# A change to a kernel

A Trainium2 kernel in Tile. Each change is traced through the code before it is run; then its result is given, and at the end why.

## The reference

~~~python
import math
import jax, jax.numpy as jnp
from jax import lax
import numpy as np
D_MODEL = 1024
BATCH = 1
SEQ = 512
DEPTH = 1
CHUNK = 64
LEFT_CHUNKS = 8
BAND = LEFT_CHUNKS + 1
N_HEADS = 16
HEAD_DIM = 64
D_ATTN = N_HEADS * HEAD_DIM
MAX_REL = 128
D_RNN = D_MODEL
N_RG_BLOCKS = 16
RG_BLOCK = D_RNN // N_RG_BLOCKS
CONV_W = 4
RG_C = 8.0
D_FF = ((8 * D_MODEL // 3 + 255) // 256) * 256
IN_COLS = 3 * D_ATTN + 2 * D_RNN + 2 * D_MODEL
EPS = 1e-6
NEG_INF = -1e30
kernel_name = "hybrid_chunked_attn_rglru_gated_block"
def rmsnorm(x, g):
    xf = x.astype(jnp.float32)
    var = jnp.mean(xf * xf, axis=-1, keepdims=True)
    return (xf * lax.rsqrt(var + EPS) * g.astype(jnp.float32)).astype(x.dtype)
def rel_bias_band(table):
    i = jnp.arange(CHUNK)[:, None]
    m = jnp.arange(BAND * CHUNK)[None, :]
    dist = i - m + LEFT_CHUNKS * CHUNK
    idx = jnp.clip(dist, -MAX_REL, MAX_REL) + MAX_REL
    return table[:, idx]
def chunked_band_attention(q, k, v, rel_table):
    B, S, _ = q.shape
    nc = S // CHUNK
    q = q.reshape(B, nc, CHUNK, N_HEADS, HEAD_DIM)
    k = k.reshape(B, nc, CHUNK, N_HEADS, HEAD_DIM)
    v = v.reshape(B, nc, CHUNK, N_HEADS, HEAD_DIM)
    pad = jnp.zeros((B, LEFT_CHUNKS, CHUNK, N_HEADS, HEAD_DIM), k.dtype)
    kp = jnp.concatenate([pad, k], axis=1)
    vp = jnp.concatenate([pad, v], axis=1)
    kb = jnp.concatenate([kp[:, j:j + nc] for j in range(BAND)], axis=2)
    vb = jnp.concatenate([vp[:, j:j + nc] for j in range(BAND)], axis=2)
    scale = 1.0 / math.sqrt(HEAD_DIM)
    s = jnp.einsum('bnqhd,bnkhd->bhnqk', q, kb).astype(jnp.float32) * scale
    s = s + rel_bias_band(rel_table).astype(jnp.float32)[None, :, None, :, :]
    key_chunk = jnp.arange(nc)[:, None] - LEFT_CHUNKS + (jnp.arange(BAND * CHUNK)[None, :] // CHUNK)
    valid = key_chunk >= 0
    s = jnp.where(valid[None, None, :, None, :], s, NEG_INF)
    p = jax.nn.softmax(s, axis=-1).astype(v.dtype)
    o = jnp.einsum('bhnqk,bnkhd->bnqhd', p, vb)
    return o.reshape(B, S, D_ATTN)
def causal_depthwise_conv(x, w, b):
    S = x.shape[1]
    xp = jnp.pad(x, ((0, 0), (CONV_W - 1, 0), (0, 0)))
    y = sum(xp[:, j:j + S] * w[j] for j in range(CONV_W))
    return y + b
def rg_lru(x, w_r, b_r, w_i, b_i, lam):
    B, S, D = x.shape
    xb = x.reshape(B, S, N_RG_BLOCKS, RG_BLOCK)
    r = jax.nn.sigmoid(jnp.einsum('bsnd,nde->bsne', xb, w_r).reshape(B, S, D) + b_r)
    i = jax.nn.sigmoid(jnp.einsum('bsnd,nde->bsne', xb, w_i).reshape(B, S, D) + b_i)
    log_a = -RG_C * r.astype(jnp.float32) * jax.nn.softplus(-lam.astype(jnp.float32))
    a = jnp.exp(log_a)
    mult = jnp.sqrt(-jnp.expm1(2.0 * log_a))
    bx = mult * (i * x).astype(jnp.float32)
    def combine(left, right):
        a1, b1 = left
        a2, b2 = right
        return a1 * a2, a2 * b1 + b2
    _, h = lax.associative_scan(combine, (a, bx), axis=1)
    return h.astype(x.dtype)
def setup_inputs(seed: int = 0) -> dict:
    key = jax.random.key(seed)
    ks = jax.random.split(key, 20)
    L = DEPTH
    def nrm(k, shape, fan_in):
        return jax.random.normal(k, shape, jnp.float32) * (fan_in ** -0.5)
    x = jax.random.normal(ks[0], (BATCH, SEQ, D_MODEL), jnp.float32)
    norm_mix_g = 1.0 + 0.05 * jax.random.normal(ks[1], (L, D_MODEL), jnp.float32)
    w_in = nrm(ks[2], (L, D_MODEL, IN_COLS), D_MODEL)
    b_merge = 0.01 * jax.random.normal(ks[3], (L, 2 * D_MODEL), jnp.float32)
    rel_table = 0.5 * jax.random.normal(ks[4], (L, N_HEADS, 2 * MAX_REL + 1), jnp.float32)
    w_attn_out = nrm(ks[5], (L, D_ATTN, D_MODEL), D_ATTN)
    conv_w = nrm(ks[6], (L, CONV_W, D_RNN), CONV_W)
    conv_b = 0.01 * jax.random.normal(ks[7], (L, D_RNN), jnp.float32)
    w_rg_r = nrm(ks[8], (L, N_RG_BLOCKS, RG_BLOCK, RG_BLOCK), RG_BLOCK)
    b_rg_r = 0.01 * jax.random.normal(ks[9], (L, D_RNN), jnp.float32)
    w_rg_i = nrm(ks[10], (L, N_RG_BLOCKS, RG_BLOCK, RG_BLOCK), RG_BLOCK)
    b_rg_i = 0.01 * jax.random.normal(ks[11], (L, D_RNN), jnp.float32)
    u = jax.random.uniform(ks[12], (L, D_RNN), jnp.float32, 0.9, 0.999)
    a0 = u ** (1.0 / RG_C)
    rg_lambda = jnp.log(a0) - jnp.log1p(-a0)
    w_rnn_out = nrm(ks[13], (L, D_RNN, D_MODEL), D_RNN)
    w_o = nrm(ks[14], (L, D_MODEL, D_MODEL), D_MODEL)
    norm_ffn_g = 1.0 + 0.05 * jax.random.normal(ks[15], (L, D_MODEL), jnp.float32)
    w_ffn_in = nrm(ks[16], (L, D_MODEL, 2 * D_FF), D_MODEL)
    w_ffn_out = nrm(ks[17], (L, D_FF, D_MODEL), D_FF)
    final_norm_g = 1.0 + 0.05 * jax.random.normal(ks[18], (D_MODEL,), jnp.float32)
    return {"x": x, "norm_mix_g": norm_mix_g, "w_in": w_in, "b_merge": b_merge,
            "rel_table": rel_table, "w_attn_out": w_attn_out, "conv_w": conv_w,
            "conv_b": conv_b, "w_rg_r": w_rg_r, "b_rg_r": b_rg_r, "w_rg_i": w_rg_i,
            "b_rg_i": b_rg_i, "rg_lambda": rg_lambda, "w_rnn_out": w_rnn_out, "w_o": w_o,
            "norm_ffn_g": norm_ffn_g, "w_ffn_in": w_ffn_in, "w_ffn_out": w_ffn_out,
            "final_norm_g": final_norm_g}
def reference(x, norm_mix_g, w_in, b_merge, rel_table, w_attn_out, conv_w, conv_b,
              w_rg_r, b_rg_r, w_rg_i, b_rg_i, rg_lambda, w_rnn_out, w_o,
              norm_ffn_g, w_ffn_in, w_ffn_out, final_norm_g):
    h = x
    splits = [D_ATTN, 2 * D_ATTN, 3 * D_ATTN, 3 * D_ATTN + D_RNN,
              3 * D_ATTN + 2 * D_RNN, 3 * D_ATTN + 2 * D_RNN + D_MODEL]
    for l in range(DEPTH):
        xn = rmsnorm(h, norm_mix_g[l])
        u = jnp.einsum('bsd,de->bse', xn, w_in[l])
        q, k, v, xr, gr, ga, gb = jnp.split(u, splits, axis=-1)
        ya = chunked_band_attention(q, k, v, rel_table[l]) @ w_attn_out[l]
        xc = causal_depthwise_conv(xr, conv_w[l], conv_b[l])
        hr = rg_lru(xc, w_rg_r[l], b_rg_r[l], w_rg_i[l], b_rg_i[l], rg_lambda[l])
        yb = (hr * jax.nn.gelu(gr)) @ w_rnn_out[l]
        gates = jax.nn.sigmoid(jnp.concatenate([ga, gb], axis=-1) + b_merge[l])
        g_a, g_b = jnp.split(gates, 2, axis=-1)
        h = h + (g_a * ya + g_b * yb) @ w_o[l]
        hn = rmsnorm(h, norm_ffn_g[l])
        gu = hn @ w_ffn_in[l]
        g, up = jnp.split(gu, 2, axis=-1)
        h = h + (jax.nn.silu(g) * up) @ w_ffn_out[l]
    return rmsnorm(h, final_norm_g)
_drawn_inputs = setup_inputs
def setup_inputs(seed=0):
    import zlib
    import numpy as np
    out = dict(_drawn_inputs(seed))
    spreads = {}
    factors = {'norm_mix_g': 2.9,
     'b_merge': 25.827,
     'conv_b': 3.199,
     'b_rg_r': 38.212,
     'b_rg_i': 34.542,
     'norm_ffn_g': 4.39}
    for name, (base, spread) in spreads.items():
        noise = np.random.default_rng([zlib.crc32(name.encode()), seed]).standard_normal(out[name].shape)
        drawn = base * np.exp(spread * noise) if base else spread * noise
        out[name] = __import__('jax').numpy.asarray(drawn.astype(out[name].dtype))
    for name, factor in factors.items():
        out[name] = (out[name] * factor).astype(out[name].dtype)
    return out
~~~

## The kernel

This version passes the check below. Parts that the changes do not touch are left out, as marked.

~~~python
from contextlib import ExitStack
import concourse.bass as bass
import concourse.tile as tile
from concourse import mybir
from concourse._compat import with_exitstack
from concourse.masks import make_identity
F32 = mybir.dt.float32
F32R = mybir.dt.float32r
AF = mybir.ActivationFunctionType
ALU = mybir.AluOpType
PSUM = bass.MemoryType.PSUM
P = 128
D = 1024
S = 512
KT = D // P
# ... lines 16 to 19 left out
FT = DFF // P
MAXREL = 128
EPS = 1e-6
NEG = -1e30
GELU_C = 0.7978845608028654
GELU_A = 0.044715
C_Q, C_K, C_V, C_XR, C_GR, C_GA, C_GB = (i * D for i in range(7))
V_CW, V_CB, V_BR, V_BI, V_LAM, V_BM, V_GF = 0, 32, 40, 48, 56, 64, 80
# ... lines 28 to 33 stand in the diff
                 w_attn_out, conv_w, conv_b, w_rg_r, b_rg_r, w_rg_i, b_rg_i, rg_lambda,
                 w_rnn_out, w_o, norm_ffn_g, w_ffn_in, w_ffn_out, final_norm_g, out):
    nc = tc.nc
    pe, dve, act, pool, sp = nc.tensor, nc.vector, nc.scalar, nc.gpsimd, nc.sync
    def pool_of(name, bufs=1, side="left"):
        return tc.tile_pool(name=name, bufs=bufs, side=side, reuse_waits="tile")
    def opened(name, bufs=1, side="left"):
# ... lines 41 to 46 left out
    wp = ctx.enter_context(pool_of("wp", 2))
    tg_ = ctx.enter_context(pool_of("tg", 2))
# ... lines 49 to 55 left out
    dr = ctx.enter_context(tc.tile_pool(name="dr", bufs=1, space=bass.MemoryType.DRAM))
    def f(ap):
        return ap.bitcast(F32)
# ... lines 59 to 64 left out
    def split(hi, lo, src):
        act.activation(hi, src, AF.Copy)
        dve.tensor_sub(lo, src, f(hi))
    def split_pair(o, src):
        split(o[:, 0], o[:, 1], src)
    def cols(src, col, width=CW):
        return (src, col, width)
    chunks = []
    index = {}
    def plan(name, *parts, rows=0, kts=KT):
        index[name] = len(chunks)
        chunks.append((name, parts, rows, kts))
# ... lines 77 to 85 left out
    v_kinds = ("w11", "t1", "t2", "w22", "t3", "w21", "t4")
# ... lines 87 to 90 left out
    for kind in v_kinds:
# ... lines 92 to 96 left out
    for j in range(0, KT, 2):
        plan(f"ya{j}", cols(w_attn_out, j * P))
    o_kinds = ("w11", "w21", "t1", "t2", "w22", "t3", "t4")
    for kind in o_kinds:
        plan(f"o_{kind}")
    f_units = [f"f{w}{n}" for n in range(3) for w in "gu"]
    f_first = ("w11", "w21", "t4", "t1", "t2", "w22", "t3")
    for unit in f_units:
        for kind in f_first if unit == f_units[0] else v_kinds:
            plan(f"{unit}_{kind}")
    plain, paired = list(range(N_PLAIN)), list(range(N_PLAIN, FT // 2))
    def plan_out(cc, i):
        plan(f"fo{cc}_{i}", cols(w_ffn_out, cc * S, S), rows=2 * i * P, kts=2)
    def plan_block(kind, i):
        plan(f"{kind}_{i}", rows=2 * i * P)
# ... lines 112 to 115 left out
    for i in paired:
        plan_block("t12", i)
    for kind in ("t3b", "t4"):
        for i in paired:
# ... lines 120 to 123 left out
    whole, every = slice(0, CW), slice(0, S)
    raws = {}
    extra = {}
    def load(name, k):
        _, parts, rows, kts = chunks[index[name]]
        wide = sum(width for *_, width in parts)
        n = min(4 * CW // wide, kts - k)
        at = rows + k * P
        raw = out_raw_home(name) if name[:2] == "fo" else wp.tile([P, n, wide], F32, tag="raw", bufs=3, name=f"raw_{name}_{k}")
        to = 0
        for src, col, width in parts:
            sp.dma_start(out=raw[:, :, to:to + width],
                         in_=src[at:at + n * P, col:col + width].rearrange("(k p) e -> p k e", p=P))
            to += width
        raws[name, k] = raw
# ... lines 139 to 143 left out
    def out_raw_home(name):
        n = raw_count[0] = raw_count[0] + (out_room[0] is not None)
        pl, bufs = (out_room[0], 2) if n % 5 in (2, 4) else (wp, 3)
        return pl.tile([P, 2, S], F32, tag="raw", bufs=bufs, name=f"raw_{name}")
    def out_home(name):
        n = out_count[0] = out_count[0] + 1
        pl, bufs = (wp, 4) if n % 7 in (1, 2, 3, 4) else (out_room[0], 3)
        return pl.tile([P, 2, 2, S], F32R, tag="whl", bufs=bufs, name=f"whl_{name}")
    lows = []
    def high_first(hi, lo, src):
        act.activation(hi, src, AF.Copy)
        lows.append(lambda: dve.tensor_sub(lo, src, f(hi)))
# ... lines 156 to 188 stand in the diff
        if kind == "t4":
            hl = spare[0].tile([P, 2, S], F32R, tag="act", bufs=13, name=f"whl_{name}")
        else:
            hl = out_home(name)
        if kind == "t4":
# ... lines 194 to 208 stand in the diff
            high_first(hl[:, 0], hl[:, 1], raw)
            return lambda part, k, at=every: hl[:, part, at]
        low_parts()
        high_first(hl[:, 0], hl[:, 1], raw[:])
        return lambda part, k, at=every: hl[:, part, k, at]
    v_t1, v_t2 = [], []
    def v_raw(kind, kh, half, u):
        raw = wp.tile([P, 2, S], F32, tag="raw", bufs=3, name=f"raw_v_{kind}_{kh}{half}{u}")
        at = kh * S + u * CW
        for n, gr in enumerate(v_groups[half]):
            sp.dma_start(out=raw[:, :, n * CW:(n + 1) * CW],
                         in_=w_in[at:at + CW, C_V + gr * CW:C_V + (gr + 1) * CW].rearrange("(k p) e -> p k e", p=P))
        return raw[:]
    def v_weight_sums(u):
        b11, b12, b22 = v_raw("t", 0, 0, u), v_raw("t", 0, 1, u), v_raw("t", 1, 1, u)
        t1, t2 = (aw.tile([P, 2, S], F32, tag="v", bufs=4, name=f"v_t{n}_{u}")[:] for n in (1, 2))
        dve.tensor_sub(t1, b12, b11)
        dve.tensor_sub(t2, b22, t1)
        v_t1.append(t1)
        v_t2.append(t2)
    def v_weights(kind):
        hl = [wp.tile([P, 2, 2, S], F32R, tag="whl", bufs=4, name=f"whl_v_{kind}_{u}") for u in range(2)]
        for u in range(2):
            if kind == "t1":
                src = v_t1[u]
            elif kind in ("t2", "t4"):
                src = v_t2[u]
            elif kind == "t3":
                src = v_raw(kind, 0, 0, u)
                tc.keep_in_program_order(dve.tensor_sub(src, v_t2[u], src))
            else:
                src = v_raw(kind, int(kind[1]) - 1, int(kind[2]) - 1, u)
                if kind == "w21":
# ... lines 242 to 244 left out
    kept_sums = {(w, n): dr.tile([2, P, D], F32, name=f"{w}_t{n}") for w, n in (("o", 1), ("o", 2), ("f", 1), ("f", 2), ("f", 3))}
    kept_parts = {(w, n): dr.tile([2, P, 2 * D], F32, name=f"{w}_hl{n}") for w, n in (("o", 3), ("o", 4), ("f", 4))}
    def kept_block(dst, w, kh, half, u):
        at = kh * S + u * CW
        sp.dma_start(out=dst, in_={"o": w_o, "f": w_ffn_in}[w][at:at + CW, half * S:half * S + S].rearrange("(k p) e -> p k e", p=P))
    def sums_kept(pl, w, u):
        tiles = [pl.tile([P, 2, S], F32R, tag=f"b{n}", name=f"{w}_b{n}_{u}")[:] for n in range(4)]
        b11, b12, b21, b22 = (f(b) for b in tiles)
        for n, b in enumerate((b11, b12, b21, b22)):
            kept_block(b, w, n // 2, n % 2, u)
        tc.keep_in_program_order(dve.tensor_sub(b12, b12, b11))
# ... lines 256 to 258 left out
        for n, b in ((1, b12), (2, b22), (3, b11)):
            if (w, n) in kept_sums:
                sp.dma_start(out=kept_sums[w, n][u], in_=b.rearrange("p k e -> p (k e)"))
        for n, hi, lo in ((3, tiles[1], tiles[0]), (4, tiles[3], tiles[2])):
            if (w, n) not in kept_parts:
                continue
            act.activation(hi, f(lo), AF.Copy)
            dve.tensor_sub(lo, f(lo), f(hi))
            for part, o in enumerate((hi, lo)):
                sp.dma_start(out=kept_parts[w, n][u][:, part * D:(part + 1) * D], in_=f(o).rearrange("p k e -> p (k e)"))
    o_room = []
    def kept_weights(w, kind):
        if (w, kind) == ("f", "t4"):
            hl = [[sums_room.tile([P, 2, S], F32R, tag=f"t{1 + u}{part}", bufs=1, name=f"whl_f_t4_{u}{part}") for part in range(2)]
                  for u in range(2)]
            for u in range(2):
                for part in range(2):
                    ins = sp.dma_start(out=f(hl[u][part][:]).rearrange("p k e -> p (k e)"), in_=kept_parts[w, 4][u][:, part * D:(part + 1) * D])
                    if u == part == 0:
                        tc.keep_in_program_order(ins)
            return lambda part, k: hl[k // 2][part][:, k % 2]
        pl, bufs = (o_room[0], 2) if w == "o" and kind in ("w11", "t2", "t4") else (wp, 4)
        hl = [pl.tile([P, 2, 2, S], F32R, tag="whl", bufs=bufs, name=f"whl_{w}_{kind}_{u}") for u in range(2)]
        for u in range(2):
            if kind[0] == "t" and (w, int(kind[1])) in kept_parts:
                sp.dma_start(out=f(hl[u][:]).rearrange("p a k e -> p (a k e)"), in_=kept_parts[w, int(kind[1])][u])
                continue
            raw = wp.tile([P, 2, S], F32, tag="raw", bufs=3, name=f"raw_{w}_{kind}_{u}")
            if kind[0] == "w":
                kept_block(raw[:], w, int(kind[1]) - 1, int(kind[2]) - 1, u)
            else:
                sp.dma_start(out=raw[:].rearrange("p k e -> p (k e)"), in_=kept_sums[w, int(kind[1])][u])
            split(hl[u][:, 0], hl[u][:, 1], raw[:])
# ... lines 292 to 295 left out
    def f_raw(unit, kind, kh, side, u):
        wide = f_side(unit)
        f_loads[0] += 1
        pl, bufs = (room[0], 1) if f_loads[0] % 4 == 0 and room else (wp, 3)
        raw = pl.tile([P, 2, S], F32, tag="raw", bufs=bufs, name=f"raw_{unit}_{kind}_{kh}{side}{u}")
        at, col = kh * S + u * CW, "gu".index(unit[1]) * DFF + int(unit[2]) * 2 * S + side * wide
        sp.dma_start(out=raw[:, :, 0:wide], in_=w_ffn_in[at:at + CW, col:col + wide].rearrange("(k p) e -> p k e", p=P))
# ... lines 303 to 332 left out
    def prefetch(n):
        while len(made) < min(n, len(chunks), index.get(barrier[0], len(chunks))):
            name, parts, rows, kts = chunks[len(made)]
# ... lines 336 to 347 left out
            tiles = []
            wide = sum(width for *_, width in parts)
            step = 4 * CW // wide
            for k in range(0, kts, step):
# ... lines 352 to 360 left out
                raw = raws.pop((name, k))
# ... lines 362 to 370 left out
    def project(o, whl, c, xs, lo=0, hi=S):
# ... lines 372 to 378 left out
        sp.dma_start(out=xt[t][:], in_=x[t * P:(t + 1) * P, :])
    idle = tg_.tile([P, S], mybir.dt.bfloat16, tag="tg", name="idle")
    dve.memset(idle[:], 0.0)
    busy = ps.tile([P, S], F32, tag="mm", bufs=4, name="busy")
    for _ in range(16):
# ... lines 384 to 395 left out
        sp.dma_start(out=xt[t][:], in_=x[t * P:(t + 1) * P, :])
# ... lines 397 to 400 left out
        sp.dma_start(out=wrg_raw[0:64, :, n, :], in_=pairs[0])
        sp.dma_start(out=wrg_raw[64:128, :, 1 - n, :], in_=pairs[1])
    vr = nm.tile([NV, P], F32, name="vr")
    pool.dma_start(out=vr[V_CW:V_CW + 32, :], in_=conv_w.rearrange("w (t p) -> (w t) p", p=P))
    for at, vec, n in ((V_CB, conv_b, 8), (V_BR, b_rg_r, 8), (V_LAM, rg_lambda, 8), (V_BM, b_merge, 16),
                       (V_GF, norm_ffn_g, 8)):
# ... lines 407 to 418 left out
    def norm_half(pl, src, ssq, g, dst, half, name, whole_of, then=None, between=None, order=(0, 2, 4, 6), banks=None):
# ... lines 420 to 512 left out
    def scaled_rows(half, i, xs, rs, at, eng=None):
# ... lines 514 to 540 left out
    def chunk_in_parts(name):
        tiles = [wp.tile([P, 2, 4, CW], F32R, tag="whl", bufs=4, name=f"whl_{name}_{k}") for k in (0, 4)]
        def part(k, n, eng):
# ... lines 544 to 546 left out
            hi, lo, src = tiles[k // 4][:, 0, at], tiles[k // 4][:, 1, at], raws[name, k - k % 4][:, at]
# ... lines 548 to 565 left out
    def gate_weights():
        raw = wrg_raw[:].rearrange("p t a e -> p t (a e)")
# ... lines 568 to 609 left out
        sp.dma_start(out=b[:], in_=band)
# ... lines 611 to 614 left out
    ob_stack, obp = opened("ob", 1)
# ... lines 616 to 654 left out
    def rnn_gates(j, xc, pos, g):
        gates = []
        for n in range(2):
            gt = rw.tile([P, S], F32, tag=f"gt{n}", bufs=(2, 3)[n], name=f"gt{j}_{n}")
            for blk, po in enumerate(pos):
# ... lines 660 to 662 left out
            gates.append(gt)
        tr, ti = gates
        if j % 2 == 0:
            u_pairs.append(rw.tile([P, 2, S], F32, tag="u", bufs=2, name=f"u{j}"))
# ... lines 667 to 669 left out
        dve.scalar_tensor_tensor(u, tr[:], 1.0, u, ALU.add, ALU.mult)
        a = rw.tile([P, S], F32, tag="a", bufs=3, name=f"a{j}")
        pool.tensor_scalar(a[:], u, -1.0, 1.0, ALU.mult, ALU.add)
        dve.scalar_tensor_tensor(u, u, 2.0, u, ALU.subtract, ALU.mult)
        dve.scalar_tensor_tensor(ti[:], ti[:], 1.0, xc[:], ALU.add, ALU.mult)
        return j, u, a, ti, g
    def rnn_scan(j, u, a, ti, g):
        dve.scalar_tensor_tensor(ti[:], ti[:], 0.5, u, ALU.mult, ALU.mult)
        dve.tensor_tensor_scan(u, a[:], ti[:], 0.0, ALU.mult, ALU.add)
        dve.scalar_tensor_tensor(u, u, 0.5, g[:], ALU.mult, ALU.mult)
        if j % 2 == 0:
            rnn_pairs.append(rnp.tile([P, 2, 2, S], F32R, tag="big", bufs=4, name=f"rnn{j}"))
# ... lines 682 to 688 left out
    def gates_of(j):
        pos = [rnn_gate_products(j + c, conv[j + c][1], ("s", "mm")[c]) for c in range(2)]
        for c in range(2):
            xc, _, g = conv.pop(j + c)
            held.append(rnn_gates(j + c, xc, pos[c], g))
        act.activation(u_pairs[-1][:], u_pairs[-1][:], AF.Sqrt, scale=-1.0)
        while held:
            rnn.append(rnn_scan(*held.pop(0)))
# ... lines 697 to 715 left out
        po = tile_of(f"g{'ab'[w]}{j - j % 2}", j % 2, "t" if j < 2 and w == 0 else "mm")
        act.activation((ta, zB)[w][j], po[:], AF.Tanh, bias=hb[:, 16 + 8 * w + j:17 + 8 * w + j], scale=0.5)
    conv = {}
    with tc.manual_schedule(engines={mybir.EngineType.Activation, mybir.EngineType.DVE}):
        po = [tile_of("xr0", c, ahead=0) for c in range(2)]
        xc = [conv_in(0, po[0])]
        conv_taps(0, po[0], xc[0])
        prefetch(index["ga0"] + 1)
        xc.append(conv_in(1, po[1]))
        xch = [conv_out(0, xc[0])]
        conv_taps(1, po[1], xc[1])
        po = [tile_of("gr0", c, ahead=0) for c in range(2)]
        g = [gelu_in(0, po[0])]
        xch.append(conv_out(1, xc[1]))
        g.append(gelu_in(1, po[1]))
        prefetch(index["gb0"] + 1)
# ... lines 732 to 734 left out
    for j in range(0, KT, 2):
# ... lines 736 to 740 left out
                po = tile_of(f"gr{j}", c, "t")
                conv[j + c] += (rnn_gelu(j + c, po),)
        if j:
            gates_of(j)
        for w in range(j // 4, 2):
            for c in range(2):
# ... lines 747 to 756 stand in the diff
        return ap.rearrange("p (b i) -> p b i", i=P)
    def backwards(ap):
        return blocks(ap)[:, :, ::-1]
    def halves(e):
        own, other = slice(e * HD, e * HD + HD), slice(HD - e * HD, 2 * HD - e * HD)
        return own, other
# ... lines 763 to 766 left out
        po = mm_tile(f"po_q{pr}")
# ... lines 768 to 775 left out
    def k_tile(pr):
        po = mm_tile(f"po_k{pr}")
        project(po, weights(f"qk{pr}"), 1, xnT)
        kh = qk_pool(pr).tile([P, 2, S], F32R, tag="qk", bufs=3, name=f"kh{pr}")
        kl = qk_pool(pr).tile([P, 2, S], F32R, tag="qk", bufs=3, name=f"kl{pr}")
        for e in range(2):
            own, other = halves(e)
            act.activation(kh[own, e], po[own, :], AF.Copy)
            dve.tensor_sub(kl[own, e], po[own, :], f(kh[own, e]))
            act.activation(kh[other, e], po[own, :], AF.Copy)
            pool.tensor_copy(kl[other, e], kl[own, e])
        qk[pr] += [kh, kl]
    q_tile(0)
    k_tile(0)
    sums_kept(obp, "f", 1)
# ... lines 791 to 796 left out
    def x_block(half, kh, part):
        return xn_all[:, 4 * kh:4 * kh + 4, part, half * 256:half * 256 + 256]
    def x_sums():
        s, s3 = (zp.tile([P, 4, 256], F32, tag="late", bufs=2, name=f"v_s{n}")[:] for n in (1, 3))
        out = {}
        def parted(key, src):
            pl, tag = (aw, "v") if key == "s4" else (aw2, "pt")
            hi, lo = (pl.tile([P, 4, 256], F32R, tag=tag, bufs=4, name=f"v_{key}{n}") for n in "hl")
            split(hi[:], lo[:], src)
            out[key] = hi, lo
        def chain(dst, first_, *rest):
            (op, one, two) = first_
            tc.keep_in_program_order(op(dst, one, two))
            for op, one in rest:
                op(dst, dst, one)
        add, sub = dve.tensor_add, dve.tensor_sub
        chain(s, (add, x_block(1, 0, 0), x_block(1, 1, 0)), (add, x_block(1, 0, 1)), (add, x_block(1, 1, 1)))
# ... lines 814 to 816 left out
        chain(s3, (sub, x_block(0, 0, 0), x_block(1, 0, 0)), (add, x_block(0, 0, 1)), (sub, x_block(1, 0, 1)))
        chain(s, (sub, x_block(0, 1, 0), s), (add, x_block(0, 1, 1)))
        return out, parted, s, s3
    def v_pairs(gr, half):
        if gr in v_groups[0]:
            o = aw.tile([P, 2, S], F32R, tag="v", bufs=4, name=f"v{gr}_{half}")[:]
        elif gr == v_groups[1][0]:
# ... lines 824 to 829 left out
    def v_all(sums):
# ... lines 831 to 833 left out
        def product(banks, kind, rows, start):
            w = weights(f"v_{kind}")
            for a in range(2):
                for k in range(4):
                    if isinstance(rows, str):
                        hi, lo = (o[:, k, a * P:(a + 1) * P] for o in out[rows])
                    else:
                        hi, lo = (x_block(*rows, part)[:, k, a * P:(a + 1) * P] for part in range(2))
                    mm3(banks[a][:], hi, lo, w(0, k), w(1, k), start and k == 0, k == 3, parts=True)
# ... lines 843 to 845 left out
        def given(half, side, src):
            for a in range(2):
                for n, gr in enumerate(v_groups[side]):
# ... lines 849 to 858 left out
        v_big.append(rnp.tile([P, 2, 2, S], F32R, tag="big", bufs=4, name="v_big"))
# ... lines 860 to 871 left out
        product(y_, "w21", (0, 1), True)
        summed(x1, y_, 0, 0)
        product(x_, "t4", (1, 1), False)
# ... lines 875 to 877 left out
    def scores(h):
        pr, e = divmod(h, 2)
        q, kh, kl = qk[pr]
# ... lines 881 to 887 left out
        def products(qb):
# ... lines 889 to 891 left out
            pe.matmul(sc, qs, kh[:, e, 0:w], start=True, stop=False, skip_group_check=qb < 2)
            pe.matmul(sc, qs, kl[:, e, 0:w], start=False, stop=True, skip_group_check=qb < 2)
        products(0)
        for qb in range(NT):
# ... lines 896 to 898 left out
            dve.tensor_tensor_reduce(prob[qb][:], scs[qb][:, 0:w], bias[:, S - w:S], -1.0, 3e38, ALU.add, ALU.min, nmax[:, qb:qb + 1])
# ... lines 900 to 905 left out
    def transposed(h, prob):
        pp = [aw2.tile([P, 2, S], F32R, tag="pt", bufs=4, name=f"pp{h}_{i}") for i in range(3)]
        for i, kbs in enumerate(((0,), (1,), (2, 3))):
# ... lines 909 to 919 left out
    def weigh(h, pp):
        pr, e = divmod(h, 2)
        own, other = halves(e)
        if e == 0:
            oacc.append(tg_.tile([P, S], F32, tag="tg", name=f"oacc{pr}"))
        acc = oacc[pr]
        po = mm_tile(f"o{h}")
        for kb in range(NT):
            i, lo, n = ((0, 0, 512), (1, 0, 384), (2, 0, 256), (2, 256, 128))[kb]
            st = vs[pr // 2][kb][:, pr % 2, 2 * e:2 * e + 2].rearrange("p a d -> p (a d)")
            for part in range(2):
                pe.matmul(po[:, S - n:S], st, pp[i][:, part, lo:lo + n], start=kb == 0 and part == 0, stop=kb == NT - 1 and part == 1)
        act.activation(acc[own, :], po[other, :], AF.Copy)
        dve.tensor_add(acc[own, :], po[own, :], acc[own, :])
        if e == 1:
            if pr % 2 == 0:
                aT_pairs.append(rnp.tile([P, 2, 2, S], F32R, tag="big", bufs=4, name=f"aT{pr}"))
            o = aT_pairs[-1][:, pr % 2]
            split(blocks(o[:, 0]), blocks(o[:, 1]), backwards(acc[:]))
            aT.append(o)
# ... lines 940 to 949 left out
    for j in range(KT):
        if j in (4, 6):
            probs[j // 2 - 2] = scores(j // 2 - 2)
        po = mm_tile(f"po_yb{j}")
# ... lines 954 to 956 left out
        dve.scalar_tensor_tensor(zB[j], zB[j], 1.0, po[:], ALU.add, ALU.mult)
    with tc.manual_schedule(engines={mybir.EngineType.PE}):
        v_all(sums)
        for h in range(HEADS):
            pp = transposed(h, probs.pop(h))
            fill(h)
# ... lines 963 to 972 stand in the diff
    ow_stack, owp = opened("ow")
    barrier[0] = "fo0_3"
    m_all, mT = features(xnp, "xn", "mT")
    ms_all, msT = features(msp, "ms", "ms")
    o_room.append(owp)
    low_, high_ = slice(0, 256), slice(256, S)
    for j in range(KT):
# ... lines 980 to 985 stand in the diff
        if j < 4:
            s3 = tg_.tile([P, 256], F32, tag="tg", name=f"ms3_{j}")
            dve.tensor_sub(s3[:], ta[j][:, low_], ta[j][:, high_])
            split(msT[j][:, 0, high_], msT[j][:, 1, high_], s3[:])
        else:
# ... lines 991 to 1002 left out
    ht = [hp.tile([P, D], F32, name=f"h{t}") for t in range(NT)]
# ... lines 1004 to 1006 left out
    bl = {(kh, half): hnp.tile([P, 2, 4, 256], F32R, name=f"hn{kh}{half}") for kh, half in ((0, 0), (1, 0), (1, 1))}
# ... lines 1008 to 1016 left out
    def o_product(banks, kind, rows, start):
        w = weights(f"o_{kind}", 2)
        src, kh, half = m_rows[rows]
        for a in range(2):
            toks = slice(half * 256 + a * P, half * 256 + (a + 1) * P)
            for k in range(4):
                mm3(banks[a][:], src[:, 4 * kh + k, 0, toks], src[:, 4 * kh + k, 1, toks], w(0, k), w(1, k),
                    start and k == 0, k == 3, parts=True)
    def o_add(banks, half, cc, last=False):
        for a in range(2):
            t = 2 * half + a
            hs = ht[t][:, cc * S:(cc + 1) * S]
            ins = dve.scalar_tensor_tensor(hs, banks[a][:], 0.5, hs, ALU.mult, ALU.add)
            if half == a == cc == 0 and not last:
                tc.keep_in_program_order(ins)
            if last:
                junk = tg_.tile([P, S], F32, tag="tg", name=f"hj{t}_{cc}")
                act.activation(junk[:], hs, AF.Square, accum_out=q2[t][:, cc:cc + 1])
    def o_rows(half):
        for a in range(2):
            t = 2 * half + a
            q = cp.tile([P, 1], F32, tag="ssq", bufs=4, name=f"hsq{t}")
            dve.tensor_reduce(q[:], q2[t][:], mybir.AxisListType.X, ALU.add)
            hsq.append(q[:])
    ox, oz = ([mm_tile(f"o_{n}{a}") for a in range(2)] for n in "xz")
    oy = [mm_tile(f"o_y{a}", "t") for a in range(2)]
    def o_last_rows(jp):
        if jp == 4:
            o_product(ox, "t4", "x22", False)
# ... lines 1046 to 1049 left out
    o_product(ox, "w11", "x11", True)
    o_add(ox, 0, 0)
    o_product(oy, "w21", "x12", True)
    o_add(oy, 0, 0, True)
    o_product(oz, "t1", "s1", True)
    o_add(oz, 1, 1)
    tc.keep_in_program_order(act.activation(warm[:], eps_t[:], AF.Sqrt))
    o_product(ox, "t2", "s2", False)
    o_add(ox, 0, 1)
    o_product(oz, "w22", "s4", False)
    o_add(oz, 0, 1, True)
    o_rows(0)
    o_product(ox, "t3", "s3", False)
# ... lines 1063 to 1076 left out
    f_rows = {"w11": (0, 0), "w21": (1, 0), "t4": (1, 1), "t1": "s1", "t2": "s2", "w22": "s4", "t3": "s3"}
    def f_product(banks, unit, kind, start, ahead=1, of=(0, 1), ks=range(4)):
        w = weights(f"{unit}_{kind}", ahead)
        rows = f_rows[kind]
# ... lines 1081 to 1085 left out
    def f_banks(unit, name, tag="mm"):
# ... lines 1087 to 1093 left out
    def gated(unit, half, side, banks, keep=None):
        for a in range(2):
            o = sg[2 * half + a, side]
            if unit[1] == "g":
# ... lines 1098 to 1100 left out
                if unit == f_units[0] and half == side == a == 0:
                    tc.keep_in_program_order(ins)
            else:
                if keep:
                    dve.tensor_add(keep[a], banks[a], keep[a])
                (pool if keep and (unit != f_units[-1] or side) else dve).tensor_mul(o, o, keep[a] if keep else banks[a])
# ... lines 1107 to 1115 left out
    def turn(n=2):
        for _ in range(min(n, len(turns))):
            turns.pop(0)()
# ... lines 1119 to 1125 left out
    def first_products(jp):
        n = (4, 6, 0, 2).index(jp)
        if n:
            f_product(fy, "fg0", "w21", True, of=((n - 1) // 2,), ks=((0, 1), (2, 3))[(n - 1) % 2])
    def turned_in(jp):
        return fz if jp in (6, 2) else [mm_tile(f"pt_ffn1_{jp + j}", "s") for j in range(2)]
    f_product(fx, "fg0", "w11", True)
    kept(x1, fx)
    norm_half(x32p, ht, hsq, gf, hn_at, 1, "ffn", f_at, None, first_products, (4, 6, 0, 2), turned_in)
    f_product(fy, "fg0", "w21", True, of=(1,), ks=(2, 3))
    gated("fg0", 0, 0, fy, x1)
    def of_x(kh, half, i):
        return x32[2 * kh + i][:, :, half * 256:half * 256 + 256]
# ... lines 1139 to 1141 left out
    def x_sum(n, op, in0, in1):
        for i in range(2):
            ins = op(own_half(n, i), in0(i), in1(i))
            if i == 0 and n != "s1":
                tc.keep_in_program_order(ins)
            split(bt[n][:, 0, 2 * i:2 * i + 2], bt[n][:, 1, 2 * i:2 * i + 2], own_half(n, i))
    x_sum("s1", dve.tensor_add, lambda i: of_x(0, 1, i), lambda i: of_x(1, 1, i))
    f_product(fz, "fg0", "t4", True)
# ... lines 1150 to 1155 left out
    room.append(sc)
    fz = f_banks("fg0", "t", "t")
    f_product(fz, "fg0", "t1", True)
    kept(z1, fz)
    f_product(fx, "fg0", "t2", False)
    kept(x2, fx)
    f_product(fz, "fg0", "w22", False)
    gated("fg0", 0, 1, fz, x2)
    f_product(fx, "fg0", "t3", False)
# ... lines 1165 to 1167 left out
    def split_act(i):
        o = act2[i]
        if i == 0:
            hi = acp.tile([P, 2, S], F32R, tag="act", bufs=13, name=f"act_hi{i}")
        else:
            hi = sums_room.tile([P, 2, S], F32R, tag=("t10", "t11", "t20", "t21")[i - 1], bufs=1, name=f"act_hi{i}")
        lo = acp.tile([P, 2, S], F32R, tag="act", bufs=13, name=f"act_lo{i}")
        act.activation(hi[:], o[:], AF.Copy)
        (dve if i > 2 else pool).tensor_sub(lo[:], o[:], f(hi[:]))
# ... lines 1177 to 1184 stand in the diff
            sg = {(t, side): sc.tile([P, S], F32, tag="sg", bufs=8, name=f"sg{n}_{t}{side}")[:, 0:f_side(unit)]
                  for t in range(NT) for side in range(2)}
            fx = f_banks(unit, "x")
            fz = f_banks(unit, "z")
        else:
            fz = f_banks(unit, "z")
# ... lines 1191 to 1195 left out
        f_product(fx, unit, "w11", True)
        kept(x1, fx)
        spare_work("w11")
        turn()
        f_product(fz, unit, "t1", True)
        kept(z1, fz)
        spare_work("t1")
        turn()
        f_product(fx, unit, "t2", False)
        kept(x2, fx)
        spare_work("t2")
# ... lines 1207 to 1209 left out
        f_product(fz, unit, "w22", False)
        gated(unit, 0, 1, fz, x2)
        spare_work("w22")
# ... lines 1213 to 1215 left out
        f_product(fx, unit, "t3", False)
        gated(unit, 1, 1, fx, z1)
        fy = f_banks(unit, "y", "t")
        f_product(fy, unit, "w21", True)
        gated(unit, 0, 0, fy, x1)
        spare_work("w21")
        f_product(fx, unit, "t4", False, 2 if last else 1)
        gated(unit, 1, 0, fx)
        spare_work("t4")
# ... lines 1225 to 1232 left out
    def pair_tile(i, name):
        if spare_tags:
            return sums_room.tile([P, 2, 2, 256], F32R, tag=spare_tags.pop(), bufs=1, name=f"{name}{i}")
        return ohp[0].tile([P, 2, 2, 256], F32R, tag="act", bufs=PAIR_TILES, name=f"{name}{i}")
    def a_first(i):
        o, left[i] = act2[i], pair_tile(i, "left")
        split(left[i][:, :, 0], left[i][:, :, 1], o[:, :, 0:256])
    def a_sums(i):
# ... lines 1241 to 1250 stand in the diff
    def a_last(i):
        split(right_[i][:, 0, 0], right_[i][:, 0, 1], act2[i][:, 1, 256:])
    def out_pair(o, t, i, w, start=False, at=every):
        for c in range(2):
            toks = slice(t * P, (t + 1) * P)
            mm3(o, actT[2 * i + c][0][:, toks], actT[2 * i + c][1][:, toks], w(0, c, at), w(1, c, at),
                start and c == 0, False, parts=True)
# ... lines 1258 to 1266 stand in the diff
        junk = tg_.tile([P, S], F32, tag="tg", name=f"oj{t}_{i}")
        act.activation(junk[:, at], hs, AF.Square, accum_out=osq[t][:, i:i + 1])
    scaled = {}
    def h_scale(cc, t, at=every):
        if t not in scaled:
            scaled[t] = ohp[0].tile([P, D], F32, tag="act", bufs=PAIR_TILES, name=f"hg{t}")
        n = slice(cc * S + at.start, cc * S + at.stop)
        dve.tensor_mul(scaled[t][:, n], ht[t][:, n], g_fin[:, n])
    parts = {}
    def out_norm(t, i):
        part = cp.tile([P, 1], F32, tag="part", bufs=5, name=f"part{t}_{i}")
        dve.tensor_scalar(part[:], osq[t][:, i:i + 1], 1.0 / D, parts[t][:, 0:1] if i else EPS, ALU.mult, ALU.add)
        parts[t] = part
    def h_norm(t, i):
        o = scaled[t]
        sd = cp.tile([P, 1], F32, tag="sd", bufs=4, name=f"osd{t}")
        act.activation(sd[:], osq[t][:, i:i + 1], AF.Sqrt, bias=parts[t][:], scale=1.0 / D)
# ... lines 1284 to 1287 left out
        sp.dma_start(out=out[t * P:(t + 1) * P, 384:], in_=o[:, 384:])
# ... lines 1289 to 1291 left out
    def spread(todo, n):
        for _ in range(min(n, len(todo))):
            todo.pop(0)()
    with tc.manual_schedule(engines={mybir.EngineType.PE, mybir.EngineType.DVE, mybir.EngineType.Activation}):
        po = [bank("mm", f"po_out0_{t}") for t in range(NT)]
        firsts = [lambda i=i: a_first(i) for i in paired]
        sums = [lambda i=i: a_sums(i) for i in paired]
        for i in plain:
# ... lines 1300 to 1304 left out
            if i == 0:
# ... lines 1306 to 1309 left out
                ohp.append(ctx.enter_context(pool_of("act_hi", 1, "right")))
# ... lines 1311 to 1316 left out
        pq = [bank("s", f"p_out{a}") for a in range(2)]
        last_pairs = paired[-3:]
        def two_sided(one, two, then=None):
            held_ = []
            for n, i in enumerate(paired):
                one(n, i)
                if i in last_pairs:
                    held_.append(lambda n=n, i=i: two(n, i))
                else:
                    two(n, i)
                if then:
                    then(n)
            for what in held_:
                what()
        pw = {}
        def p_one(n, i):
            pw[i] = weights(f"fo0_{i}", 4 if n < 4 else 2)
            if n == 0:
                for t in (2, 3):
                    h_add(0, t, po[t][:])
            for a in range(2):
                out_block(pq[a][:], left[i], 0, a, pw[i], 0, n == 0)
            if i == paired[-1]:
                for a in range(2):
                    h_add(0, a, pq[a][:])
# ... lines 1342 to 1351 left out
        po = [bank("mm", f"po_out1_{t}") for t in range(NT)]
# ... lines 1353 to 1357 left out
        todo = [lambda i=i: a_second(i) for i in paired]
        qq = [bank("t", f"q_out{a}") for a in range(2)]
        def t_one(n, i):
            spread(sums, 1)
            pw[i] = weights(f"t12_{i}", min(4, len(paired) - 1 - n))
            for a in range(2):
# ... lines 1364 to 1370 stand in the diff
                out_block(qq[a][:], right_[i], 1, a, pw[i], 0, n == 0)
        two_sided(t_one, t_two, lambda n: spread(todo, n > 3))
        for a in range(2):
            h_add(1, 2 + a, qq[a][:])
        spread(todo, len(todo))
        weights(f"t3b_{paired[-1]}", 0)
        if plain[:-2]:
            h_add(1, 3, po[3][:, CW:S], slice(CW, S))
        for i in paired:
            a_last(i)
        weights(f"t4_{paired[3]}", 0)
        g_fin = acp.tile([P, D], F32, tag="act", bufs=13, name="g_fin")
        pool.dma_start(out=g_fin[:], in_=final_norm_g.partition_broadcast(P))
        ws = [weights(f"t3b_{i}", 0) for i in paired]
        pairs_ = list(zip(ws, paired))
        for some in (pairs_[:-6], pairs_[-6:]):
            for w, i in some:
                for a in range(2):
# ... lines 1389 to 1395 stand in the diff
                    out_block(qq[a][:], left[i], 1, a, w, 1, False)
        for a in range(2):
            h_scale(0, a)
            out_norm(a, 0)
        wl = [weights(f"fo1_{i}", 0) for i in plain[-2:]]
        for a in range(2):
            for i in paired:
                out_block(pq[a][:], right_[i], 0, a, weights(f"t4_{i}", 0), 0, False)
            h_add(1, a, qq[a][:])
            if a:
                h_sum(0, 2, pq[0][:], 0)
        h_scale(0, 2)
    with tc.manual_schedule(engines={mybir.EngineType.PE, mybir.EngineType.DVE}):
        pieces = [*((t, every) for t in range(3)), (3, slice(0, CW)), (3, slice(CW, S))]
        last = bank("t", "po_last")
        for n, (t, at) in enumerate(pieces):
            o = po[t][:, at] if n < 4 else last[:, 0:CW]
            for i, w in zip(plain[-2:], wl):
                out_pair(o, t, i, w, (n == 4 or not plain[:-2]) and i == plain[-2], at)
            if n == 0:
                h_sum(0, 3, pq[1][:], 0)
# ... lines 1417 to 1426 left out
_INS = ["x", "norm_mix_g", "w_in", "b_merge", "rel_table", "w_attn_out", "conv_w", "conv_b", "w_rg_r", "b_rg_r",
        "w_rg_i", "b_rg_i", "rg_lambda", "w_rnn_out", "w_o", "norm_ffn_g", "w_ffn_in", "w_ffn_out", "final_norm_g"]
def kernel(**inputs):
# ... lines 1430 to 1434 left out
    for name in _INS:
# ... lines 1436 to 1439 left out
        args.append(nc.dram_tensor(f"in_{name}_dram", a.shape, mybir.dt.from_np(a.dtype), kind="ExternalInput").ap())
    args.append(nc.dram_tensor("out_0_dram", (S, D), F32, kind="ExternalOutput").ap())
# ... lines 1442 to 1444 left out
    return r.results[0]["out_0_dram"].reshape(1, S, D)
~~~

## The check

Each version is built for the chip and then run in the instruction-level simulator with its race detector on. The run must end, and the outputs must be finite and agree with the reference within bounds. A version can fail by a data race, a semaphore race, a deadlock, NaN or inf, wrong values, a read of memory that it has not written, or a refusal by the build. The simulator fills memory that was never written with NaN and refuses most reads of bytes that still belong to an earlier tile. Tile gives a tile its slot at its first write; tiles of one tag take their slots in the order in which the code first writes them, while other ready work may be reordered; a deadlock over slots is found when the kernel is built.

## Change 1, to the kernel above

~~~diff
--- before.py
+++ after.py
@@ -28,6 +28,9 @@
 NV = 88
 CW = 256
 N_PLAIN = 3
+GROUP = 2
+COPIES = [1] * 16
+ADDS = {"ya": 1, "fu0": 1, "fg1": 1}
 PAIR_TILES = 2 * (11 - N_PLAIN) - (4 - (N_PLAIN - 1))
 @with_exitstack
 def block_kernel(ctx: ExitStack, tc: tile.TileContext, x, norm_mix_g, w_in, b_merge, rel_table,
@@ -156,33 +159,28 @@
     def low_parts(n=0):
         while len(lows) > n:
             lows.pop(0)()
-    out_kept = {i: dr.tile([2, P, D], F32, name=f"out_t{i}") for i in paired}
-    out_raw, t4_raw = [], {}
-    to_keep = list(paired)
-    def out_blocks(tiles, i, at=every):
-        for n, raw in enumerate(tiles):
-            rows = (2 * i + n) * P
-            sp.dma_start(out=raw, in_=w_ffn_out[rows:rows + P, :].rearrange("p (c n) -> p c n", c=2)[:, :, at])
-        out_raw.append((tiles, i, at))
-    def out_sums_kept():
-        (one, two), i, at = out_raw.pop(0)
-        tc.keep_in_program_order(dve.tensor_sub(one[:, 1], one[:, 1], one[:, 0]))
-        dve.tensor_sub(two[:, 1], two[:, 1], one[:, 1])
-        dve.tensor_sub(one[:, 0], two[:, 1], one[:, 0])
-        dve.tensor_sub(two[:, 0], two[:, 0], two[:, 1])
-        for n, raw in enumerate((one, two)):
-            sp.dma_start(out=out_kept[i][n].rearrange("p (c n) -> p c n", c=2)[:, :, at], in_=raw)
-    halves_left = []
-    def out_half():
-        if out_raw:
-            out_sums_kept()
-        elif halves_left or to_keep:
-            if not halves_left:
-                i = to_keep.pop(0)
-                halves_left.extend((i, slice(lo, lo + CW)) for lo in (0, CW))
-            i, at = halves_left.pop(0)
-            tiles = [tg_.tile([P, 2, CW], F32, tag="tg", name=f"half_out{i}_{at.start}_{n}")[:] for n in range(2)]
-            out_blocks(tiles, i, at)
+    t4_raw = {}
+    groups = [paired[n:n + GROUP] for n in range(0, len(paired), GROUP)]
+    out_t = {(kind, i): (dr.tile([P, len(g), S], F32, name=f"out_{kind}_{g[0]}"), g.index(i))
+             for g in groups for kind in ("t1", "t2", "t3", "t4") for i in g}
+    def out_t_at(kind, i):
+        t, n = out_t[kind, i]
+        return t[:, n]
+    def out_rows(g, kh, half):
+        rows = w_ffn_out[2 * g[0] * P:2 * (g[-1] + 1) * P, half * S:half * S + S]
+        return rows.rearrange("(i k p) n -> k p i n", k=2, p=P)[kh]
+    def out_copy(kind, g):
+        sp.dma_start(out=out_t[kind, g[0]][0][:], in_=out_rows(g, *{"t1": (0, 1), "t2": (1, 1), "t3": (1, 1), "t4": (1, 0)}[kind]))
+    def out_add(kind, g):
+        what = {"t1": lambda: out_rows(g, 0, 0), "t3": lambda: out_rows(g, 0, 1),
+                "t2": lambda: out_t["t1", g[0]][0][:], "t4": lambda: out_t["t2", g[0]][0][:]}[kind]()
+        pool.dma_start(out=out_t[kind, g[0]][0][:], in_=what, accum_op=ALU.add, max_dma_last_dim=4096)
+    copies = [(out_copy, kind, g) for kinds in (("t1", "t3"), ("t2",), ("t4",)) for g in groups for kind in kinds]
+    adds = [(out_add, kind, g) for kinds in (("t1", "t3"), ("t2",), ("t4",)) for g in groups for kind in kinds]
+    def step(todo, n=1):
+        for _ in range(min(n, len(todo))):
+            what, *of = todo.pop(0)
+            what(*of)
     def out_sums(name, rows):
         kind, i = name.split("_")
         i = int(i)
@@ -194,15 +192,16 @@
             if i not in t4_raw:
                 raw = out_raw_home(name)
                 for n, i_ in enumerate(paired[i - paired[0]:][:2]):
-                    sp.dma_start(out=raw[:, n], in_=out_kept[i_][1, :, 0:S])
+                    sp.dma_start(out=raw[:, n], in_=out_t_at("t4", i_))
                     t4_raw[i_] = raw[:, n]
             raw = t4_raw[i]
         else:
             raw = out_raw_home(name)
         if kind == "t12":
-            sp.dma_start(out=raw[:], in_=out_kept[i][:, :, S:].rearrange("c p n -> p c n"))
+            sp.dma_start(out=raw[:, 0], in_=out_t_at("t1", i))
+            sp.dma_start(out=raw[:, 1], in_=out_t_at("t2", i))
         elif kind == "t3b":
-            sp.dma_start(out=raw[:, 0], in_=out_kept[i][0, :, 0:S])
+            sp.dma_start(out=raw[:, 0], in_=out_t_at("t3", i))
             sp.dma_start(out=raw[:, 1], in_=w_ffn_out[rows + P:rows + 2 * P, S:])
         else:
             low_parts()
@@ -747,10 +746,6 @@
                 gate(w, j + c)
             if j == w == 0:
                 gates_of(j)
-        if j in (0, 2):
-            for tags in (("b0", "b1"), ("b2", "b3"))[j > 0:]:
-                out_blocks([f(obp.tile([P, 2, S], F32R, tag=tag, name=f"{tag}_out{j}")[:]) for tag in tags], to_keep.pop(0))
-                out_sums_kept()
         if j:
             sums_kept(obp, "oof"[j // 2 - 1], (0, 1, 0)[j // 2 - 1])
     def blocks(ap):
@@ -963,10 +958,7 @@
             if h + 2 < HEADS:
                 probs[h + 2] = scores(h + 2)
             weigh(h, pp)
-            if h in (1,):
-                out_sums_kept()
-            if h + 1 in (1,):
-                out_blocks([wp.tile([P, 2, S], F32, tag="raw", bufs=3, name=f"raw_out{h}_{n}")[:] for n in range(2)], to_keep.pop(0))
+            step(copies, COPIES[h])
     aw2_stack.close()
     aw_stack.close()
     ms_stack, msp = opened("ms")
@@ -980,6 +972,7 @@
         py = mm_tile(f"po_ya{j}")
         project(py, weights(f"ya{j - j % 2}", 2 if j >= 4 else 1), j % 2, aT)
         dve.scalar_tensor_tensor(ta[j], ta[j], 1.0, py[:], ALU.add, ALU.mult)
+        step(adds, ADDS["ya"])
         dve.tensor_add(ta[j], ta[j], zB[j])
         at = low_ if j < 4 else every
         split(mT[j][:, 0, at], mT[j][:, 1, at], ta[j][:, at])
@@ -1177,8 +1170,8 @@
         for c in range(2):
             actT[2 * i + c] = (hi[:, c], lo[:, c])
     def spare_work(kind):
-        if unit in f_units[1:5] and kind in ("w11", "t1", "w22", "t4"):
-            out_half()
+        if unit in ADDS and kind in ("w11", "t1", "w22", "w21"):
+            step(adds, ADDS[unit])
     for unit in f_units[1:]:
         n, last = int(unit[2]), unit == f_units[-1]
         if unit[1] == "g":
@@ -1241,10 +1234,10 @@
         o, right_[i] = act2[i], pair_tile(i, "right")
         s = tg_.tile([P, 2, 256], F32, tag="tg", name=f"s_{i}")
         a11, a12, a21, a22 = (o[:, c, t * 256:t * 256 + 256] for t in range(2) for c in range(2))
-        dve.tensor_add(s[:, 1], a21, a22)
+        dve.tensor_sub(s[:, 1], a21, a22)
         dve.tensor_sub(s[:, 0], s[:, 1], a11)
         dve.tensor_sub(a11, a11, a21)
-        dve.tensor_sub(a12, a12, s[:, 0])
+        dve.tensor_add(a12, a12, s[:, 0])
         split(right_[i][:, :, 0], right_[i][:, :, 1], s[:])
     def a_second(i):
         split(left[i][:, :, 0], left[i][:, :, 1], act2[i][:, :, 0:256])
@@ -1258,9 +1251,9 @@
     def out_block(o, lhs, which, a, w, k, start, at=every):
         toks = slice(a * P, (a + 1) * P)
         mm3(o, lhs[:, which, 0, toks], lhs[:, which, 1, toks], w(0, k, at), w(1, k, at), start, False, parts=True)
-    def h_add(cc, t, po, at=every):
+    def h_add(cc, t, po, at=every, less=False):
         hs = ht[t][:, cc * S + at.start:cc * S + at.stop]
-        dve.tensor_add(hs, po, hs)
+        (dve.tensor_sub if less else dve.tensor_add)(hs, *((hs, po) if less else (po, hs)))
     def h_sum(cc, t, po, i, at=every):
         hs = ht[t][:, cc * S + at.start:cc * S + at.stop]
         dve.tensor_add(hs, po, hs)
@@ -1364,7 +1357,7 @@
                 out_block(pq[a][:], right_[i], 0, a, pw[i], 1, False)
             if i == paired[-1]:
                 for a in range(2):
-                    h_add(1, a, pq[a][:])
+                    h_add(1, a, pq[a][:], less=True)
                 weights(f"t3b_{paired[1]}", 0)
         def t_two(n, i):
             for a in range(2):
@@ -1389,7 +1382,7 @@
                     out_block(pq[a][:], left[i], 0, a, w, 0, False)
             if some is not pairs_ and len(some) == 6:
                 for a in range(2):
-                    h_add(1, 2 + a, pq[a][:])
+                    h_add(1, 2 + a, pq[a][:], less=True)
                 weights(f"t4_{paired[-1]}", 0)
             for w, i in some:
                 for a in range(2):
~~~

### Trace

1. Hunks in order.
   - Constants `GROUP = 2`, `COPIES = [1] * 16` and `ADDS` are added.
   - The SBUF sums in `out_sums_kept` and the `out_kept` DRAM tiles go. DRAM tiles in `out_t`, lookup `out_t_at`, `out_copy` on the SP queue, accumulating `out_add` on the Pool queue, and `step` come.
   - `out_sums` reads its t4, t12 and t3b sources through `out_t_at`.
   - The gate loop loses its writes to obp tags b0 to b3.
   - The head loop loses its `raw` loads and gains `step(copies, COPIES[h])`.
   - The ya loop gains `step(adds, ADDS["ya"])`.
   - `spare_work` steps adds for two units.
   - `a_sums` changes two signs.
   - `h_add` gains `less`, used in two calls on bank pair `pq`.

2. Algebra of the sums. Old: T1 = b12-b11, T2 = b22-T1, T3 = b22-b12, and the stored fourth is b21-T2. New from the copies and adds: t1 = b12+b11, t3 = b22+b12, t2 = b22+t1, t4 = b21+t2. New activations: s1 = a21-a22, s2 = s1-a11, s3 = a11-a21, s4 = a12+s2. Take the old scheme with a12, a22, b12 and b21 negated. The product is kept except that column half 1 is negated. There T1 = -t1, T2 = t2, T3 = t3, S4 = -s4. Hence C12 = -(a11b11 + s2t2) + s1t1 + s4b22, C22 = -(a11b11 + s2t2 + s3t3) + s1t1, and C21 = a11b11 + s2t2 + s3t3 + a22t4.

3. Do the calls carry those signs? `h_add(1, a, pq[a][:], less=True)` comes after a11b11 and s2t2. The second `less=True` comes after s3t3. `qq` holds s1t1 and later s4b22 (`left[i], 1, a, w, 1`), and is added with plus. `h_sum(0, 2, pq[0][:], 0)` takes the sum with a22t4 positively. All four quadrants agree. The lines that form a12b21 are left out, but both of its operands change sign in the scheme, so the product does not.

4. Operands of the subtraction: `hs, po` are one SBUF and one PSUM tensor on VectorE. The Trainium skill's page on PSUM allows at most one tensor input from PSUM, so this is legal. `a_sums` works on SBUF only.

5. Shapes. DFF is 2816, so FT = 22, `paired` is 3 to 10, and `groups` is [3,4], [5,6], [7,8], [9,10]. For [3,4], `out_rows` takes rows 768 to 1279. The rearrangement gives 2 x 128 x 2 x 512, and index `kh` leaves [128, 2, 512], the shape of `out_t[...][0][:]`. Element (p, i, n) is row (2i+kh)*128+p of the slice, which is the row that `out_blocks` took. Each accumulate uses fp32 on both sides and goes out on Pool, where the DMA page puts accumulation. Destination elements are named once each.

6. Are all steps taken? `copies` has 8 entries for t1/t3, 4 for t2 and 4 for t4: 16, one per head. `adds` likewise has 16. The ya loop runs 8 times and takes all t1 and t3 adds. Unit fu0 takes four t2 adds at w11, t1, w22 and w21, and fg1 takes four t4 adds. t2 += t1 for group 3 comes after t1's add in code, and t4 += t2 comes after t2's add. The first tile of each pair is therefore complete before the `fo` chunks, which `barrier[0] = "fo0_3"` holds back from `fo0_3` on.

7. Is the accumulate ordered against its copy and its readers? The accumulate reads and later writes its destination, and the DMA page warns that it must wait for the earlier DMA's semaphore. Copy, add and read of `out_t[kind, g[0]][0]` name one DRAM tile, and tile access history gives these accesses their waits. That closes the order for g[0]. The g[1] members need a look at which tile object they name.

8. The comprehension is
   `out_t = {(kind, i): (dr.tile([P, len(g), S], F32, name=f"out_{kind}_{g[0]}"), g.index(i))` followed by `for g in groups for kind in (...) for i in g}`.
   The value expression runs for every i, the call `dr.tile(...)` included. First trip: g=[3,4], kind t1, i=3 makes tile A, index 0. Second trip: i=4 makes another tile B under the same name, index 1. A middle trip with g=[7,8], kind t3, i=8 makes a second tile named out_t3_7. The last, g=[9,10], kind t4, i=10, makes a second out_t4_9. So 32 tile objects exist for 16 intended buffers.

9. Who writes B? `out_copy` writes `out_t[kind, g[0]][0][:]`, which is A. `out_add` also writes `out_t[kind, g[0]][0][:]`, and its inner sources are `out_t["t1", g[0]]` and `out_t["t2", g[0]]`, again A. No printed line stores through `out_t[kind, g[1]]`.

10. Who reads B? For chunk t12_4, `sp.dma_start(out=raw[:, 0], in_=out_t_at("t1", i))` with i = 4 resolves to B[:, 1]. t3b_4 reads its own second tile, and the t4 path with `paired[i - paired[0]:][:2]` starting at i=3 reads `out_t_at("t4", 4)`. The chunks for 6, 8 and 10 do the same. Every one of these reads a tile that has no write.

11. Could B share A's bytes and so hold the right sums? If B did share A's bytes, index 1 would have the data wanted. Even so B has no write of its own, and the bytes still belong to the earlier tile A. The check refuses most reads of bytes that still belong to an earlier tile; whether a read of a DRAM tile is among them is not printed. If B has its own space, the bytes were never written. With its own space, B's read fails; a builder that rejects a duplicate name or an unwritten tile would move it to a build refusal, and no printed line shows that.

12. Remaining places. The removed obp blocks were loaded and consumed inside their own pair of calls, and `sums_kept` still writes all four b tags itself. The removed head-loop loads took `raw` slots and their reader `out_sums_kept()` goes with them. `step` inside `prefetch` is a local name assigned there, so it does not clash with the new function. `unit` in `spare_work` is bound by the loop before the call.

13. Weighing: signs, counts, shapes and engine rules agree. The second member of every group is looked up in a tile that nothing writes, on every schedule. The first such read is the t12_4 load or, if planned earlier, another chunk of pair 4. The forecast is a refused read of unwritten or foreign bytes, with a build refusal as the smaller possibility.

Verdict before the run: it reads memory that it has not written, or goes out of bounds (chance of passing: 12 in 100).

### Result

The version produced NaN or inf.

~~~text
NonfiniteError: out_t1_3_93 has 65536 nan elements, 100%
~~~

## Trying a fix

Steps 8 to 10 hold. The 65536 NaN elements of `out_t1_3_93` are 128 × 512, one `[:, n]` slice, matching `out_t_at("t1", 4)` on the unwritten second tile. A repair must share one tile per kind and group, for all 16 pairs.

~~~diff
--- before.py
+++ after.py
@@ -162,6 +162,8 @@
     t4_raw = {}
     groups = [paired[n:n + GROUP] for n in range(0, len(paired), GROUP)]
-    out_t = {(kind, i): (dr.tile([P, len(g), S], F32, name=f"out_{kind}_{g[0]}"), g.index(i))
-             for g in groups for kind in ("t1", "t2", "t3", "t4") for i in g}
+    out_t = {(kind, i): (shared, n)
+             for g in groups for kind in ("t1", "t2", "t3", "t4")
+             for shared in [dr.tile([P, len(g), S], F32, name=f"out_{kind}_{g[0]}")]
+             for n, i in enumerate(g)}
     def out_t_at(kind, i):
         t, n = out_t[kind, i]
~~~

Each kind and group now calls `dr.tile` once, so both members read the tile that `out_copy` and `out_add` fill, and Tile can order those reads behind the accumulates. The tile count falls from 32 to 16. The remaining risk is a fault that NaN hid: a sign in the left-out products, or a new wait on a late load that closes a cycle over `raw` slots. The algebra recounts correctly, so a pass is likely. Chance of passing: 85 in 100.

The patched version passed the check.

The passing run confirms that one shared tile per kind and group removes the unwritten reads; the patched version was not run on a chip. The patch cures the fault: the members read the tile that `out_copy` and `out_add` fill. It gives up no part of the change and adds no wait between accesses that were meant to be independent. The cycle over `raw` slots that the forecast allowed for did not appear.

## Why change 1 failed

The deciding rule is Python's evaluation order, read from the code: the value expression of a comprehension runs once per trip of the innermost loop, so an allocation in it is repeated for every member, and an equal base name does not merge the tiles. That the simulator fills memory that was never written with NaN is the check's stated rule. By the code a chip would be harmed too: the program never stores the sums where the reader looks, so the products would use stale bytes (not run). Before the change, `out_kept` had one tile per `i`, written and read under that key.

The trace in hindsight. The verdict was right about the cause, a read of a tile that nothing writes; the check reported it as NaN rather than as a refused read. Steps 8 to 10 decided it and hold. Step 13's forecast of "a refused read of unwritten or foreign bytes" is right in substance: the read was stopped, by a NonfiniteError that names the tile read. Step 11's doubt about shared bytes is likely settled for separate storage, and no build refusal came. Step 6's claim that the barrier holds the `fo` chunks back from `fo0_3` on rests partly on left-out lines. The patched version's pass supports the signs of steps 2 and 3, the shapes of step 5 and the counts of step 6.

To carry over. When a change shares one buffer among several dictionary keys, count how often the allocation call inside the comprehension runs, and check that the key used by the writer and the key used by each reader give the same tile object.
